# A change to a kernel

A Trainium2 kernel in Tile. Each change is traced through the code before it is run; then its result is given, and at the end why.

## The inputs

From the reference program:

~~~python
D_MODEL = 1024
BATCH = 1
SEQ = 512
DEPTH = 1
CHUNK = 64
H_A = 8
D_A = 64
H_I = 4
D_I = 64
TOPK_MAX = 256
SPARSE_Q_BLOCK = 32
H_B = 4
D_B = 64
DENSE_Q_BLOCK = 128
D_FF = ((8 * D_MODEL + 3 * 256 - 1) // (3 * 256)) * 256
RMS_EPS = 1e-6
MASK_VALUE = -1e30
W_QA = H_A * D_A
W_KA = H_A * D_A
W_VA = H_A * D_A
W_QB = H_B * 2 * D_B
W_KB = H_B * 2 * D_B
W_VB = H_B * 2 * D_B
W_QI = H_I * D_I
W_KI = D_I
W_WI = H_I
W_G = 2 * D_MODEL
_WIDTHS = [W_QA, W_KA, W_VA, W_QB, W_KB, W_VB, W_QI, W_KI, W_WI, W_G]
SPLITS = [int(v) for v in np.cumsum(_WIDTHS)[:-1]]
W_IN = int(sum(_WIDTHS))
kernel_name = 'hybrid_dsa_diffattn_gated_block'
_drawn_inputs = setup_inputs
def setup_inputs(seed: int = 0) -> dict:
    key = jax.random.key(seed)
    ks = jax.random.split(key, 24)
    f32 = jnp.float32
    def w(k, shape, fan_in, gain=1.0):
        return jax.random.normal(k, shape, f32) * (gain * fan_in ** -0.5)
    def g(k, n):
        return 1.0 + 0.02 * jax.random.normal(k, (DEPTH, n), f32)
    return {
        'x': jax.random.normal(ks[0], (BATCH, SEQ, D_MODEL), f32),
        'c': jax.random.normal(ks[1], (BATCH, D_MODEL), f32),
        'w_ada': w(ks[2], (DEPTH, D_MODEL, 6 * D_MODEL), D_MODEL, 0.5),
        'b_ada': 0.02 * jax.random.normal(ks[3], (DEPTH, 6 * D_MODEL), f32),
        'norm1_g': g(ks[4], D_MODEL),
        'w_in': w(ks[5], (DEPTH, D_MODEL, W_IN), D_MODEL),
        'qn_a': g(ks[6], D_A),
        'kn_a': g(ks[7], D_A),
        'qn_b': g(ks[8], D_B),
        'kn_b': g(ks[9], D_B),
        'lam_q1': 0.1 * jax.random.normal(ks[10], (DEPTH, D_B), f32),
        'lam_k1': 0.1 * jax.random.normal(ks[11], (DEPTH, D_B), f32),
        'lam_q2': 0.1 * jax.random.normal(ks[12], (DEPTH, D_B), f32),
        'lam_k2': 0.1 * jax.random.normal(ks[13], (DEPTH, D_B), f32),
        'subln_g': g(ks[14], 2 * D_B),
        'w_up_a': w(ks[15], (DEPTH, H_A * D_A, D_MODEL), H_A * D_A),
        'w_up_b': w(ks[16], (DEPTH, H_B * 2 * D_B, D_MODEL), H_B * 2 * D_B),
        'w_o': w(ks[17], (DEPTH, D_MODEL, D_MODEL), D_MODEL),
        'norm2_g': g(ks[18], D_MODEL),
        'w_ff1': w(ks[19], (DEPTH, D_MODEL, D_FF), D_MODEL),
        'w_ff3': w(ks[20], (DEPTH, D_MODEL, D_FF), D_MODEL),
        'w_ff2': w(ks[21], (DEPTH, D_FF, D_MODEL), D_FF),
    }
def setup_inputs(seed=0):
    import zlib
    import numpy as np
    out = dict(_drawn_inputs(seed))
    spreads = {}
    factors = {'norm1_g': 4.969,
     'qn_a': 8.0,
     'kn_a': 8.0,
     'qn_b': 8.0,
     'kn_b': 8.0,
     'lam_q1': 200.0,
     'lam_k1': 2.677,
     'lam_q2': 47.8,
     'lam_k2': 8.863,
     'subln_g': 24.622,
     'norm2_g': 8.0}
    for name, (base, spread) in spreads.items():
        noise = np.random.default_rng([zlib.crc32(name.encode()), seed]).standard_normal(out[name].shape)
        drawn = base * np.exp(spread * noise) if base else spread * noise
        out[name] = __import__('jax').numpy.asarray(drawn.astype(out[name].dtype))
    for name, factor in factors.items():
        out[name] = (out[name] * factor).astype(out[name].dtype)
    return out
~~~

## The kernel

This version passes the check below. Parts that the changes do not touch are left out, as marked.

~~~python
import heapq
from contextlib import ExitStack, contextmanager
import numpy as np
import concourse.bass as bass
import concourse.tile as tile
from concourse import bass_isa, mybir
from concourse._compat import with_exitstack
F32 = mybir.dt.float32
BF16 = mybir.dt.bfloat16
F32R = mybir.dt.float32r
AF = mybir.ActivationFunctionType
ALU = mybir.AluOpType
AX = mybir.AxisListType
P = 128
S = 512
D = 1024
DFF = 2816
NB = 4
EPS = 1e-6
LAMBDA_INIT = 0.2
MASKED = -3.0e38
TAKEN = -3.4e38
BIG = 1.0e30
A_SLOPE = [2.0 ** -(h + 1) for h in range(8)]
B_SLOPE = [2.0 ** -(2 * (h + 1)) for h in range(4)]
C_T, C_SC, N_CST = 0, 512, 520
V_BS, V_BH, V_G1, V_BS2, V_BH2, V_G2, V_QA, V_KA, V_QB, V_KB, V_SUB, V_CC, V_EYE = 0, 8, 16, 24, 32, 40, 48, 49, 50, 51, 52, 53, 61
N_VEC = 61 + P
QUADS = ["qb0", "kb0", "vb0", "qb1", "kb1", "vb1", "qa0", "ka0", "va0", "qa1", "ka1", "va1"]
QCOL = {"qa": 0, "ka": 512, "va": 1024, "qb": 1536, "kb": 2048, "vb": 2560}
PROG = """scores s8 g0 qb1 vb0 B1 vb1 B0 g3 qa0 g13 g12 kb1 ka0 s9 s8 s9 B2 va0 s99 s8 qa1 g10 B3 g8 ka1 A2 A0 A3 va1
A1 l2 A4 A6 l2 g2 g9 g5 A5 l2 A7 u0 g1 l2 u1 k1 g11 k1 g14 k1 g7 k1 g15 k1 u2 k1 u3 k1 g4 k1 g6 u4 u5 u6 u7 l99 k99"""
PROG = PROG.split()
NP, FD = 8, 1
def _units():
    u = [("p", k) for k in range(8)]
    for w in PROG:
        if w in QUADS:
            u += [(w, 0), (w, 1)]
        elif w[0] == "g":
            u.append(("g", int(w[1:])))
        elif w[0] == "u":
            u.append(("up", int(w[1:])))
    u += [("o", k, h) for h in range(2) for k in range(4)]
    for j in range(22):
        u += [("f1", j), ("f3", j)]
    for k in range(NP):
        u += [("fe", k), ("fo", k)]
    for k in range(NP):
        u += [("go", k), ("gt", k)]
    u += [("f2", j) for j in range(2 * NP, 22)]
    return u
UNITS = _units()
UIX = {u: i for i, u in enumerate(UNITS)}
def _consts():
    c = np.zeros((P, N_CST), np.float32)
    p = np.arange(P)[:, None]
    u = np.arange(S)[None, :]
    t = np.abs(p + 384 - u).astype(np.float32)
    t[0:64, 448:512] = BIG
    c[:, C_T:C_T + S] = t
    for j in range(4):
        c[0:64, C_SC + j] = -0.125 / A_SLOPE[2 * j]
        c[64:128, C_SC + j] = -0.125 / A_SLOPE[2 * j + 1]
        c[:, C_SC + 4 + j] = -0.125 / B_SLOPE[j]
    return c
def _pack(inp):
    f = {k: np.asarray(v) for k, v in inp.items()}
    w_in = f["w_in"][0]
    def stat(w):
        k = w.shape[0] // P
        return w.reshape(k, P, w.shape[1]).transpose(1, 0, 2).reshape(P, -1)
    wun = np.zeros((len(UNITS), P, 1024), np.float32)
    for i, u in enumerate(UNITS):
        if u[0] == "p":
            w = w_in[128 * u[1]:128 * u[1] + 128]
            w = np.concatenate([w[:, 3072:3396], w[:, 1536:1792], w[:, 2048:2304]], axis=1)
        elif u[0] in QUADS:
            c = QCOL[u[0][:2]] + 256 * int(u[0][2])
# ... lines 80 to 83 left out
        elif u[0] == "up":
            c = slice(128 * u[1], 128 * u[1] + 128)
            w = np.concatenate([stat(f["w_up_a"][0][:, c]), stat(f["w_up_b"][0][:, c])], axis=1)
        elif u[0] == "o":
# ... lines 88 to 103 left out
    def tcol(i):
        return sec[i].T.reshape(8, P, 1024)
# ... lines 106 to 108 left out
    def col(v):
        return v.reshape(8, P).T
# ... lines 111 to 116 left out
    for c, n in ((V_QA, "qn_a"), (V_KA, "kn_a"), (V_QB, "qn_b"), (V_KB, "kn_b")):
        vec[:, c] = np.tile(f[n][0], 2)
# ... lines 119 to 132 left out
W_MOVE, L_MOVE, S_MOVE = 250, -200, -100
ON_DVE = ('f1', 'f3', 'f2', 'p', 'o', 'up') + tuple(('g', j) for j in (14, 7, 15, 4, 6))
NRAW, NW, NT = 4, 3, 36
DMA_LAG = 2000.0
PE_SLACK = 300.0
FS = 2
DUP_POOL = ('kb0', 'kb1', 'ka0')
HA = 4, 4, 4, 1
XS = (0, 1, 2)
ADA_TAG = "pt"
PC, XE, IB, H_MOVE, GT = 4, 4, 8, 40, 1
LA = 2
NS, NSX, NPT = 4, 6, 4
AI = (0, 1, 2, 3)
BI = (0, 1, 2, 3)
class Ref:
    def __init__(self, v, chain=(), key=None):
        self.v, self.chain, self.key = v, chain, key
    def _add(self, f):
        return Ref(self.v, self.chain + (f,), self.key)
    def __getitem__(self, k):
        return self._add(lambda t: t[k])
    def rearrange(self, p, **kw):
        return self._add(lambda t: t.rearrange(p, **kw))
    def spread(self, shape, axis=None):
        if axis is None:
            return self._add(lambda t: t.to_broadcast(shape))
        return self._add(lambda t: t.unsqueeze(axis).to_broadcast(shape))
    def r(self):
        return self._add(lambda t: t.bitcast(F32R))
    def half(self):
        return self._add(lambda t: t.bitcast(BF16))
    def k(self, key):
        return Ref(self.v, self.chain, key)
    def get(self):
        t = self.v.real()
        for f in self.chain:
            t = f(t)
        return t
class Buf(Ref):
    def __init__(self, pool, tag, shape, name):
        super().__init__(self)
        self.pool, self.tag, self.shape, self.name = pool, tag, shape, name
        self.tile = None
        self.writes, self.reads, self.left = {}, {}, 0
    def real(self):
        if self.tile is None:
            self.tile = self.pool.tile(self.shape, F32, name=self.name, tag=self.tag)
        return self.tile
def _hits(table, key):
    if key is None:
        return [o for l in table.values() for o in l]
    if isinstance(key, frozenset):
        return [o for k in key for o in table.get(k, [])] + table.get(None, [])
    return table.get(key, []) + table.get(None, [])
class Op:
    __slots__ = ("eng", "cost", "fn", "need", "then", "bufs", "new", "prio", "ready", "end", "lat", "start", "last", "seq", "table", "port")
class Order:
    HOP, FREE = 70.0, 200.0
    HOPS = {("PE", "PE"): 0, ("PE", "ACT"): 197, ("PE", "DVE"): 196, ("ACT", "ACT"): 153, ("ACT", "DVE"): 131, ("ACT", "PE"): 230,
            ("ACT", "POOL"): 159, ("DVE", "DVE"): 127, ("DVE", "ACT"): 128, ("DVE", "PE"): 256, ("DVE", "POOL"): 155,
            ("POOL", "DVE"): 60, ("POOL", "POOL"): 100, ("POOL", "PE"): 200, ("POOL", "ACT"): 100}
    BANKS = "mm", "sb", "tb"
    FIFO = ("raw", "whi", "wlo", "h", "m", "sx", "pt", "sb")
    def __init__(self):
        self.ops, self.shift = [], 0
    def op(self, eng, cost, fn, r=(), w=(), lat=0.0, also=(), after=(), table=None, port=False):
        o = Op()
        o.eng, o.cost, o.fn, o.lat = eng, cost, fn, lat
        o.prio = len(self.ops) + self.shift
        o.then, o.ready, o.end, o.last, o.seq = [], 0.0, None, None, len(self.ops)
        o.table, o.port = table, port
        deps, bufs = set(after), {}
        for x in r:
            deps.update(_hits(x.v.writes, x.key))
# ... lines 208 to 217 left out
        for x in w:
            if x.key is None:
                x.v.writes, x.v.reads = {None: [o]}, {}
            else:
                for k in x.key if isinstance(x.key, frozenset) else (x.key,):
                    x.v.writes[k] = [o]
                    x.v.reads.pop(k, None)
        deps.discard(o)
        o.need = len(deps)
# ... lines 227 to 236 left out
    def moved(self, d):
        self.shift += d
        yield
        self.shift -= d
    def plan(self, slots):
# ... lines 242 to 244 left out
        for o in self.ops:
            for b in o.bufs:
                if b.tag in line and id(b) not in seen:
                    seen.add(id(b))
                    line[b.tag].append((o.prio, id(b)))
# ... lines 250 to 260 left out
        while heap:
            now = heap[0][0]
            while heap and heap[0][0] <= now:
                _, _, what, o = heapq.heappop(heap)
                if what == "ready":
                    heapq.heappush(ready[o.eng], (o.prio, len(out), id(o), o))
                elif what == "done":
                    for b in o.bufs:
                        b.left -= 1
                        if b.left == 0 and b.tag in free:
                            free[b.tag] += 1
            for e in engs:
# ... lines 273 to 276 left out
                while ready[e]:
                    x = heapq.heappop(ready[e])
                    new = {}
                    for b in x[3].bufs:
                        if id(b) not in taken and b.tag in free:
                            new[b.tag] = new.get(b.tag, 0) + 1
                    late = any(b.tag in line and id(b) not in taken and line[b.tag][-1] != id(b) for b in x[3].bufs)
                    if late or (e == "DVE" and x[3].port and port > now):
                        held.append(x)
                        continue
# ... lines 287 to 296 left out
                for b in pick.bufs:
                    if id(b) not in taken:
# ... lines 299 to 301 left out
                        if b.tag in line:
                            line[b.tag].pop()
                at[e] = now + pick.cost
                if pick.port:
                    if port > now:
                        at[e] += port - now
                    port = at[e]
                if pick.table is not None and pick.table != table:
                    table = pick.table
                    at[e] += 1290.0
# ... lines 312 to 315 left out
                n += 1
                heapq.heappush(heap, (pick.end + (self.HOP if e == "DMA" else self.FREE), n, "done", pick))
                n += 1
                for d in pick.then:
                    x = pick.end + self.HOPS.get((e, d.eng), self.HOP)
                    if d.eng == "PE" and e in ("ACT", "DVE", "POOL"):
                        x += PE_SLACK
                    if x > d.ready:
# ... lines 324 to 332 left out
    def issue(self, slots):
        for o in self.plan(slots)[0]:
            o.fn()
@with_exitstack
def _body(ctx: ExitStack, tc: tile.TileContext, a, out):
    nc = tc.nc
    G = Order()
    pools, slots = {}, {}
    def pool(tag, shape, bufs, space=None):
        kw = {} if space is None else {"space": space}
        pools[tag] = (ctx.enter_context(tc.tile_pool(name="p" + tag, bufs=bufs, **kw)), shape)
        slots[tag] = bufs
    def new(tag, name):
        p, shape = pools[tag]
        return Buf(p, tag, shape, name)
    def pair(tag, name):
        if tag in ("m", "pt"):
            b = new(tag, name)
            return b[:, 0:512].k(0), b[:, 512:1024].k(1)
        return new(tag, name), new(tag, name)
    cpool = ctx.enter_context(tc.tile_pool(name="const", bufs=1))
    def const(n, name):
        return Buf(cpool, name, [P, n], name)
# ... lines 356 to 361 left out
    pool("s", [P, 512], NS)
    pool("sx", [P, 512], NSX)
    pool("pt", [P, 1024], NPT)
    pool("sm", [P, 16], 24)
    pool("mm", [P, 512], 4, bass.MemoryType.PSUM)
    pool("sb", [P, 512], 2, bass.MemoryType.PSUM)
    pool("tb", [P, 512], 2, bass.MemoryType.PSUM)
    exps = []
    def g(x):
        return x.get() if isinstance(x, Ref) else x
    def refs(*xs):
        return [x for x in xs if isinstance(x, Ref)]
    def act(o, i, n, f=AF.Copy, bias=None, scale=1.0, accum=None, also=(), after=()):
        def fn():
            if f == AF.Copy and bias is None and not isinstance(scale, Ref) and scale == 1.0:
                nc.scalar.copy(g(o), g(i))
            elif f == AF.Copy and bias is None:
                nc.scalar.mul(g(o), g(i), g(scale))
            else:
                kw = {}
                if bias is not None:
                    kw["bias"] = g(bias)
                if accum is not None:
                    kw["accum_out"] = g(accum)
                nc.scalar.activation(g(o), g(i), f, scale=g(scale), **kw)
        table = f if f in (AF.Exp, AF.Sigmoid, AF.Silu) else None
        k, psum = len(refs(bias, scale, accum)), isinstance(i.v, Bank)
        op = G.op("ACT", (52 if psum else 94) + 0.833 * n + 93 * k, fn, refs(i, bias, scale), refs(o, accum), also=also,
                  after=exps if f == AF.Sigmoid else after, table=table)
        if f == AF.Exp:
            exps.append(op)
        return op
    def dve(n, fast, fn, r, w, k=0, two=()):
        G.op("DVE", 69 + (0.52 if fast else 1.04) * n + 61 * k, fn, refs(*r), refs(*w),
             port=bool(two) and not any(isinstance(x.v, Bank) for x in two))
    def sub(o, i, j, n):
        dve(n, False, lambda: nc.vector.tensor_sub(g(o), g(i), g(j)), (i, j), (o,), two=(i, j))
    def add(o, i, j, n):
        dve(n, False, lambda: nc.vector.tensor_add(g(o), g(i), g(j)), (i, j), (o,), two=(i, j))
    def mul(o, i, j, n):
        dve(n, False, lambda: nc.vector.tensor_mul(g(o), g(i), g(j)), (i, j), (o,), two=(i, j))
    def ts(o, i, s1, op0, n, s2=None, op1=None, fast=True):
        kw = {} if op1 is None else {"op1": op1}
        dve(n, fast, lambda: nc.vector.tensor_scalar(g(o), g(i), g(s1), g(s2), op0=op0, **kw), (i, s1, s2), (o,), len(refs(s1, s2)),
            (i,) if fast else ())
    def stt(o, i, s, j, op0, op1, n):
        dve(n, False, lambda: nc.vector.scalar_tensor_tensor(g(o), g(i), g(s), g(j), op0=op0, op1=op1), (i, s, j), (o,), len(refs(s)), (i, j))
    def padd(o, i, j, n):
        G.op("POOL", 147 + 2.106 * n, lambda: nc.gpsimd.tensor_add(g(o), g(i), g(j)), refs(i, j), refs(o), port=True)
    def ttr(o, i, j, scale, init, op0, op1, acc, n):
        dve(n, False, lambda: nc.vector.tensor_tensor_reduce(g(o), g(i), g(j), scale, init, op0, op1, g(acc)), (i, j), (o, acc), two=(i, j))
    def rsum(o, i, n):
        dve(n, False, lambda: nc.vector.tensor_reduce(g(o), g(i), axis=AX.X, op=ALU.add), (i,), (o,))
    def recip(o, i, n):
        dve(8 * n, False, lambda: nc.vector.reciprocal(g(o), g(i)), (i,), (o,))
    def rpow(o, i, m):
        G.op("POOL", 300 + 165 * m, lambda: nc.gpsimd.tensor_tensor(g(o), g(i), g(mhalf[:, 0:1].spread([P, m])), op=ALU.pow),
             refs(i, mhalf), refs(o))
    def rstd(ssq, n, m):
        v, r = new("sm", "v")[:, 0:m], new("sm", "r")[:, 0:m]
        if n == 1:
            ts(v, ssq, EPS, ALU.add, m)
        else:
            ts(v, ssq, 1.0 / n, ALU.mult, m, EPS, ALU.add)
        rpow(r, v, m)
        return r
    def cp(o, i, n):
        return act(o.r(), i, n)
    def sb(o, i, hi, n):
        sub(o.r(), i, hi, n)
    def psub(o, i, hi, n):
        G.op("POOL", 147 + 2.106 * n, lambda: nc.gpsimd.tensor_sub(g(o.r()), g(i), g(hi)), (i, hi), (o,), port=True)
    def dma(o, src, kb, q="SP"):
        eng = {"SP": nc.sync, "ACT": nc.scalar, "POOL": nc.gpsimd}[q]
        G.op("DMA", max(300, kb * 2.55), lambda: eng.dma_start(g(o), src), (), (o,), lat=DMA_LAG)
    class Bank(Buf):
        def __init__(self, name, tag="mm"):
            super().__init__(pools[tag][0], tag, pools[tag][1], name)
            self.count = 0
        def mm(self, ap, lhsT, rhs, n):
            i = self.count
            self.count += 1
            G.op("PE", max(107, 13.4 + n / 2.4),
                 lambda: nc.tensor.matmul(g(ap), g(lhsT.r()), g(rhs.r()), start=i == 0, stop=i == self.count - 1), refs(lhsT, rhs), (ap,))
        def three(self, ap, wh, wl, mh, ml, n):
            self.mm(ap, wh, mh, n)
            self.mm(ap, wh, ml, n)
            self.mm(ap, wl, mh, n)
        def two(self, ap, q, qs, k, kl, ks, n):
            self.mm(ap, q[:, qs], k[:, ks], n)
            self.mm(ap, q[:, qs], kl[:, ks], n)
        def tr(self, ap, in_, idt):
            G.op("PE", 109, lambda: nc.tensor.transpose(g(ap), g(in_), g(idt)), refs(in_, idt), (ap,))
# ... lines 455 to 475 left out
    def split(u):
        if u not in raws:
            load(u)
        if u[0] in ("fe", "go"):
            return
        if u[0] == "fo":
            e, o = raws.pop(("fe", u[1]))[0], raws.pop(u)[0]
            (e0, e1), (o0, o1) = ([x[:, 512 * h:512 * h + 512].k(h) for h in range(2)] for x in (e, o))
            sub(e1, e1, e0, 512)
            sub(o1, o1, e1, 512)
            sub(o0, o0, o1, 512)
            for v, x in ((("fe", u[1]), e), (u, o)):
                hi, lo = new("whi", "whi"), new("wlo", "wlo")
                cp(hi, x, 1024)
                sb(lo, x, hi, 1024)
                splits[v] = (hi, lo)
            return
        if u[0] == "gt":
            o, t = raws.pop(("go", u[1]))[0], raws.pop(u)[0][:, 0:512]
            sub(t, o[:, 512:1024], t, 512)
            for v, x, n in ((("go", u[1]), o, 1024), (u, t, 512)):
                hi, lo = new("whi", "whi")[:, :n], new("wlo", "wlo")[:, :n]
                cp(hi, x, n)
                sb(lo, x, hi, n)
                splits[v] = (hi, lo)
            return
        t, n = raws.pop(u)
        if u[0] == "f2" and u[1] >= 19:
            hi, lo = ([new("t", "f2") for _ in range(2)] for _ in range(2))
            for h in range(2):
                cp(hi[h], t[:, 512 * h:512 * h + 512], 512)
                sb(lo[h], t[:, 512 * h:512 * h + 512], hi[h], 512)
            splits[u] = hi, lo
            return
        hi = new("whi", "whi")
        if u[0] == "p":
            lo = new("wlo", "wlo")
            for x, c, m in ((n, slice(324, 836), 512), (t, slice(0, 324), 324)):
                cp(hi[:, c].k(m), x, m)
                (sb if "p" in ON_DVE else psub)(lo[:, c].k(m), x, hi[:, c].k(m), m)
            splits[u] = (hi, lo)
            return
        cp(hi[:, :n], t[:, :n], n)
        lo = new("wlo", "wlo")
        (sb if u[0] in ON_DVE or u in ON_DVE else psub)(lo[:, :n], t[:, :n], hi[:, :n], n)
        splits[u] = (hi, lo)
    def ahead(upto):
        upto = min(upto, len(UNITS))
        while nxt[0] < upto:
            u = UNITS[nxt[0]]
            with G.moved(-W_MOVE if nxt[0] > 16 else 0):
                (split_o if u[0] == "o" else split)(u)
            nxt[0] += 1
    def take(u):
        ahead(UIX[u] + 1 + (LA if u[0] != "p" or u[1] > 6 else 0))
        return splits.pop(u)
# ... lines 532 to 539 left out
    warm = new("sm", "warm")
    act(warm[0:1, 0:1], ones[0:1, 0:1], 1, AF.Silu)
    for h in range(2):
        b = Bank("cs", "tb")
        G.op("PE", 860, lambda b=b, h=h: nc.tensor.matmul(g(b), g(ones[0:1, :]), g(crow[0:1, 512 * h:512 * h + 512]), start=True, stop=True),
             (ones, crow), (b,))
        act(cs[:, 512 * h:512 * h + 512].k(h), b, 512, AF.Silu)
    dma(vec, a["vec"], 95)
    xr_ = {}
    for two in ((0, 1), (2, 3)):
        q, j = new("sm", "ssq"), [new("s", "junk").half() for _ in range(2)]
        act(j[0], xs[two[0]], 1024, AF.Square, scale=1.0 / 32, accum=q[:, 0:1].k(0))
        ttr(j[1], xs[two[1]], xs[two[1]], 1.0 / 1024, 0.0, ALU.mult, ALU.add, q[:, 1:2].k(1), 1024)
        r = rstd(q[:, 0:2], 1, 2)
        for i in range(2):
            xr_[two[i]] = r[:, i:i + 1]
    def scale_x(t):
        if t in XS:
            act(xs[t], xs[t], 1024, scale=xr_[t])
        else:
            ts(xs[t], xs[t], xr_[t], ALU.mult, 1024)
# ... lines 561 to 566 left out
    def one(c, j):
        return c[:, j:j + 1].k(j)
    def ada_col(s, cb):
        for i in range(2):
            w = new("raw" if s or i else ADA_TAG, "raw")
            dma(w, a["adat"][s][cb][i], 512)
            ttr(w, w, cs, 1.0, 0.0, ALU.mult, ALU.add, one(mcol, 16 * s + 2 * cb + i), 1024)
        k = 16 * s + 2 * cb
        bh, gn = ((V_BH, V_G1), (V_BH2, V_G2))[s]
        c = 8 * s + cb
        stt(one(acol, c), one(mcol, k), bs1[:, c:c + 1], vec[:, gn + cb:gn + cb + 1], ALU.add, ALU.mult, 1)
        add(one(hcol, c), one(mcol, k + 1), vec[:, bh + cb:bh + cb + 1], 1)
    hh, hl = new("h", "hh"), new("h", "hl")
    def hs_(x, k, n0=0, n1=512):
        if k == 0:
            w = 512 // PC
            return x[:, k, n0:n1].k(frozenset((0, p) for p in range(PC) if n0 < p * w + w and n1 > p * w))
        return x[:, k, n0:n1].k(k)
    def make_h(cb):
        b, f = Bank("xT", "tb"), new("t", "xT")
        pieces = PC if cb == 0 else 1
        n = 512 // pieces
        for p in range(pieces):
            for t in range(p * NB // pieces, (p + 1) * NB // pieces):
                b.tr(b[:, t * P:(t + 1) * P].k(p), xs[t][:, cb * P:(cb + 1) * P], ident)
            c = slice(p * n, p * n + n)
            act(f[:, c].k(p), b[:, c].k(p), n, AF.Identity, bias=one(hcol, cb), scale=one(acol, cb))
            h, l = (x[:, cb, c].k((0, p) if cb == 0 else cb) for x in (hh, hl))
            cast = cp(h, f[:, c].k(p), n)
            sb(l, f[:, c].k(p), h, n)
        return cast
    def stat_mm(bank, w, k, c=None, m=128, n0=0, n1=512, key=None):
        c = k * P if c is None else c
        ws = slice(c, c + m)
        bank.three(bank[:m, 0:n1 - n0], w[0][:, ws].k(key), w[1][:, ws].k(key), hs_(hh, k, n0, n1), hs_(hl, k, n0, n1), n1 - n0)
    def quad_mm(banks, w, k, t, w0=None, key=None):
        bank = banks[t // 2]
        c = (t % 2) * 256
        w0 = (k % 4) * 256 if w0 is None else w0
        ws = slice(w0, w0 + 256)
        n0 = t * P
        bank.three(bank[:, c:c + 256], hs_(hh, k, n0, n0 + P), hs_(hl, k, n0, n0 + P), w[0][:, ws].k(key), w[1][:, ws].k(key), 256)
    gk, gtmp, sub8 = const(8, "gk"), const(2, "gtmp"), const(1, "sub8")
    def make_gains():
        mul(gtmp[:, 0:1], vec[:, V_QA:V_QA + 1], vec[:, V_KA:V_KA + 1], 1)
        mul(gtmp[:, 1:2], vec[:, V_QB:V_QB + 1], vec[:, V_KB:V_KB + 1], 1)
        ts(gk[:, 0:4], cst[:, C_SC:C_SC + 4], gtmp[:, 0:1], ALU.mult, 4)
        ts(gk[:, 4:8], cst[:, C_SC + 4:C_SC + 8], gtmp[:, 1:2], ALU.mult, 4)
        ts(sub8, vec[:, V_SUB:V_SUB + 1], 1.0 - LAMBDA_INIT, ALU.mult, 1)
    store = {}
    HALF = slice(0, 64), slice(64, 128)
    def stack(out, b, n):
        for e in range(2):
            x = HALF[e]
            cp(out[e][x, :n].k(0), b[x, :n], n)
        for e in range(2):
            x, y = HALF[e], HALF[1 - e]
            sb(out[e][y, :n].k(1), b[x, :n], out[e][x, :n].k(0), n)
    def pcopy(o, i, n):
        G.op("POOL", 72 + 0.95 * n, lambda: nc.gpsimd.tensor_copy(g(o.r()), g(i.r())), refs(i), refs(o))
    def pzero(o, n, after):
        G.op("POOL", 72 + 0.82 * n, lambda: nc.gpsimd.memset(g(o), 0.0), (), (o,), after=after)
    def quad_out(name, banks):
        kind, br, n = name[0], name[1], int(name[2])
        if kind == "v":
            tl = []
            if br == "a":
                tl = [new("t", "va").rearrange("p (h x) -> p h x", h=4) for _ in range(NB)]
                src = [banks[t // 2][:, (t % 2) * 256:(t % 2) * 256 + 256].rearrange("p (h x) -> p h x", h=4) for t in range(NB)]
                for q in range(2):
                    for t in (2 * q, 2 * q + 1):
                        cp(tl[t][:, :, 0:64], src[t], 256)
                    for t in (2 * q, 2 * q + 1):
                        sb(tl[t][:, :, 64:128], src[t], tl[t][:, :, 0:64], 256)
            else:
                for q in range(2):
                    h, l = new("t", "vbh"), new("t", "vbl")
                    cp(h, banks[q], 512)
                    sb(l, banks[q], h, 512)
                    tl.append((h, l))
            store[name] = tl
# ... lines 648 to 650 left out
        for q in range(2):
            sq = new("s", "sq")
            squared = act(sq, banks[q], 512, AF.Square, also=out[0] + out[1])
            rsum(ssq[:, 8 * q:8 * q + 8].k(q), sq.rearrange("p (a b) -> p a b", b=64), 512)
        r = rstd(ssq, 64, 16)
# ... lines 656 to 662 left out
        for pr in range(2):
            b = Bank("qkT", "tb")
            for t in range(NB):
                c = (t % 2) * 256 + pr * P
# ... lines 667 to 669 left out
            else:
                c = 2 * n + pr + (4 if br == "b" else 0)
                for e in range(2):
                    x, y = HALF[e], HALF[1 - e]
                    gc = gk[x, c:c + 1]
                    act(out[pr][e][x, :].k(0).r(), b[x, :], 512, scale=gc)
                    if name in DUP_POOL:
                        pcopy(out[pr][e][y, :].k(1), out[pr][e][x, :].k(0), 512)
                    else:
                        act(out[pr][e][y, :].k(1).r(), b[x, :], 512, scale=gc)
                for e in range(2):
                    x, gc = HALF[e], gk[HALF[e], c:c + 1]
# ... lines 682 to 686 left out
    def gate_out(j, b):
        gates[j] = new("t", "gate")
        act(gates[j], b, 512)
    def quad(name):
        banks = [Bank(name), Bank(name)]
        for k2 in range(2):
            w = take((name, k2))
            for t in range(NB):
                for k in range(4):
                    quad_mm(banks, w, 4 * k2 + k, t)
        quad_out(name, banks)
    nlam = const(1, "nlam")
    def make_lam():
        lj, l2, l3 = new("s", "lj"), new("sm", "l2"), new("sm", "l3")
        ttr(lj[:, 0:64], lamv[:, 0:64], lamv[:, 64:128], 1.0, 0.0, ALU.mult, ALU.add, l2[:, 0:1], 64)
        ttr(lj[:, 0:64], lamv[:, 128:192], lamv[:, 192:256], 1.0, 0.0, ALU.mult, ALU.add, l2[:, 1:2], 64)
        act(l3[:, 0:2], l2[:, 0:2], 2, AF.Exp)
        sub(nlam, l3[:, 1:2], l3[:, 0:1], 1)
        ts(nlam, nlam, LAMBDA_INIT, ALU.subtract, 1)
    for cb in range(8):
        ada_col(0, cb)
        if cb == 7:
# ... lines 709 to 711 left out
            make_gains()
            act(csc, vec[:, V_CC:V_CC + 8], 8, AF.Silu, after=(cast,))
        w = take(("p", cb))
        if cb == 0:
# ... lines 716 to 718 left out
        if cb == 0:
            bi = [Bank("idx", x) for x in ("sb", "sb", "tb")]
            bq, bk = [Bank("qb0"), Bank("qb0")], [Bank("kb0"), Bank("kb0")]
            idle = Bank("idle", "tb")
            with G.moved(60):
                for _ in range(13):
                    G.op("PE", 500, lambda: nc.tensor.matmul(g(idle[:, 0:256]), g(cs[:, 0:P]), g(cs[:, 0:256]), start=True, stop=True),
                         (cs,), (idle,))
        def index_mm():
            stat_mm(bi[2], w, cb, c=256, m=68, key=324)
            stat_mm(bi[0], w, cb, c=0, n0=128, key=324)
            stat_mm(bi[1], w, cb, c=128, n0=128, key=324)
# ... lines 731 to 741 left out
    for e in range(2):
        cp(kih[HALF[e]].k((0, e)), bi[2][0:64, :], 512)
    sb(kil[0:64].k(0), bi[2][0:64, :], kih[0:64].k((0, 0)), 512)
    cp(kil[64:128].k(1), kil[0:64].k(0), 512)
    for j in range(2):
        for e in range(2):
            x, s = HALF[e], slice(384 * e, 384 * e + 384)
            cp(qit[j][x, s].k((0, e)), bi[j][x, 0:384], 384)
        for e in range(2):
            x, y, s = HALF[e], HALF[1 - e], slice(384 * e, 384 * e + 384)
            sb(qit[j][y, s].k((1, e)), bi[j][x, 0:384], qit[j][x, s].k((0, e)), 384)
    wit = new("s", "wit")
    act(wit[64:68, :], bi[2][64:68, :], 512)
    bw = Bank("wi", "tb")
    for i in range(1, NB):
        bw.tr(bw[:, 4 * i:4 * i + 4], wit[64:68, i * P:(i + 1) * P], ident[64:68, 64:68])
    wi = const(16, "wi")
    act(wi[:, 4:16], bw[:, 4:16], 12)
    make_lam()
    m1, m2 = new("m", "sc"), new("m", "sc")
    sc = [None, m1[:, 0:256].k(1), m1[:, 256:640].k(2), m2[:, 0:512]]
    dist = [toep[:, 384:512]] + sc[1:]
    def scores(i):
        n = P * (i + 1)
        for h in range(4):
            b = Bank("score", "sb")
            e = h % 2
            c = 384 * e + (i - 1) * P
            q, qs = qit[h // 2], slice(c, c + P)
            b.mm(b[:, :n], q[:, qs].k(frozenset(((0, e), (1, e)))), kih[:, 0:n].k(frozenset(((0, 0), (0, 1)))), n)
            b.mm(b[:, :n], q[:, qs].k(frozenset(((0, e), (1, e)))), kil[:, 0:n], n)
            r = b
            act(r[:, :n], b[:, :n], n, AF.Relu)
            w = wi[:, 4 * i + h:4 * i + h + 1]
            if h == 0:
# ... lines 777 to 781 left out
    def select_round(i):
        m8 = new("sm", "m8")[:, 0:8]
        n = P * (i + 1)
        s = sc[i]
        dve(n, False, lambda: nc.vector.max(g(m8), g(s)), (s,), (m8,))
        dve(n, False, lambda: nc.vector.match_replace(g(s), g(m8), g(s), TAKEN), (m8, s), (s,))
    def select_end(i):
        n = P * (i + 1)
        ts(sc[i], sc[i], TAKEN, ALU.not_equal, n, BIG, ALU.mult)
        padd(sc[i], sc[i], toep[:, 384 - P * i:512], n)
    def att_exp(q, k, e, i, d, slope, sums):
        n = P * (i + 1)
        b = Bank("S", "sb")
        qs = slice(i * P, (i + 1) * P)
        b.two(b[:, :n], q[e], qs, k[e], k[2 + e], slice(0, n), n)
        s, nm = new("sx", "sx"), new("sm", "nm")[:, 0:1]
        ttr(s[:, :n], b[:, :n], d, slope, 3.0e38, ALU.add, ALU.min, nm, n)
        act(s[:, :n], s[:, :n], n, AF.Exp, bias=nm, scale=-1.0, accum=sums)
        return s
    def place(kb, i):
        if kb == 0:
            return 0, i * P
        if kb == 1:
            return 1, (i - 1) * P
        if kb == 2:
            return 2, (i - 2) * P
        return 1, 384
    def transposed(ps):
        his, los = [], []
        for bn, n in ((0, 512), (1, 512), (2, 256)):
            b = Bank("PT", "tb")
            for i in range(NB):
                for kb in range(i + 1):
                    pb, c = place(kb, i)
                    if pb == bn:
                        b.tr(b[:, c:c + P], ps[i][:, kb * P:(kb + 1) * P], ident)
            h, l = pair("pt", "pt")
            cp(h[:, :n], b[:, :n], n)
            sb(l[:, :n], b[:, :n], h[:, :n], n)
            his.append(h)
            los.append(l)
        return his, los
    yt = {}
    def head_b(h):
# ... lines 826 to 828 left out
        for i in range(NB):
# ... lines 830 to 835 left out
            mul(ra[:, 1:2].k(1), ra[:, 1:2], nlam, 1)
            act(pm[0][:, :nn], pm[0][:, :nn], nn, scale=ra[:, 0:1].k(0))
            if i in BI:
                act(pm[1][:, :nn], pm[1][:, :nn], nn, scale=ra[:, 1:2])
                padd(pm[0][:, :nn], pm[1][:, :nn], pm[0][:, :nn], nn)
            else:
                stt(pm[0][:, :nn], pm[1][:, :nn], ra[:, 1:2], pm[0][:, :nn], ALU.mult, ALU.add, nn)
            ps.append(pm[0])
        his, los = transposed(ps)
        ot = Bank("PVb", "tb")
        for kb in range(NB):
            bn, c = place(kb, kb)
            w = S - kb * P
            vh, vl = v[kb // 2]
            vs = slice((kb % 2) * 256 + pr * P, (kb % 2) * 256 + pr * P + P)
            ot.three(ot[:, kb * P:512], vh[:, vs], vl[:, vs], his[bn][:, c:c + w], los[bn][:, c:c + w], w)
        os = new("s", "os")
        ts(os, ot, 2.0 ** 66, ALU.min, 512, -2.0 ** 66, ALU.max, fast=False)
        o = Bank("oT", "tb")
        for i in range(NB):
            o.tr(o[:, i * P:(i + 1) * P], os[:, i * P:(i + 1) * P], ident)
        sq, ss, v4, r0 = new("s", "osq"), new("sm", "oss")[:, 0:4], new("sm", "ov")[:, 0:4], new("sm", "or")[:, 0:4]
        for i in range(NB):
            act(sq[:, i * P:(i + 1) * P].k(i), o[:, i * P:(i + 1) * P], P, AF.Square, scale=2.0 ** -40, accum=ss[:, i:i + 1].k(i))
        ts(v4, ss, 2.0 ** 48, ALU.min, 4, 2.0 ** 73, ALU.mult)
        ts(v4, v4, EPS, ALU.add, 4)
        rpow(r0, v4, 4)
        stt(r0, ss, 2.0 ** 48, r0, ALU.is_lt, ALU.mult, 4)
        yn = new("s", "yn")
        mul(yn.rearrange("p (a b) -> p a b", b=P), o.rearrange("p (a b) -> p a b", b=P), r0.spread([P, 4, P], 2), 512)
        b = Bank("yT", "tb")
        for t in range(NB):
            b.tr(b[:, t * P:(t + 1) * P], yn[:, t * P:(t + 1) * P], ident)
        yh, yl = new("t", "ybh"), new("t", "ybl")
        act(yh.r(), b, 512, scale=sub8)
        stt(yl.r(), b, sub8, yh, ALU.mult, ALU.subtract, 512)
        yt["b", h] = (yh, yl)
    yfull = {}
    def head_a(h):
        n, pr = h // 4, (h % 4) // 2
        q, k, v = store[f"qa{n}"][pr], store[f"ka{n}"][pr], store[f"va{n}"]
        rows = slice(64 * (h % 2), 64 * (h % 2) + 64)
        sums, ra = new("sm", "asum"), new("sm", "ara")
        ps = [att_exp(q, k, h % 2, i, dist[i], A_SLOPE[h], sums[:, i:i + 1].k(i)) for i in range(NB)]
        recip(ra[:, 0:4], sums[:, 0:4], 4)
        for i in range(NB):
# ... lines 882 to 884 left out
            else:
                act(ps[i][:, :nn], ps[i][:, :nn], nn, scale=ra[:, i:i + 1])
        his, los = transposed(ps)
        o = Bank("PVa", "tb")
        for pt in (his, los):
            for kb in range(NB):
                bn, c = place(kb, kb)
                w = S - kb * P
                o.mm(o[:, kb * P:512], v[kb][:, h % 4, :], pt[bn][:, c:c + w], w)
        low = new("s", "ylow")
        act(low[0:64, :], o[64:128, :], 512)
        if h % 2 == 0:
            yfull[h // 2] = new("s", "yfull")
        yf = yfull[h // 2]
        add(yf[rows, :].k(h % 2), o[0:64, :], low[0:64, :], 512)
        if h % 2 == 1:
            yh, yl = new("t", "yah"), new("t", "yal")
            cp(yh, yf, 512)
            sb(yl, yf, yh, 512)
            yt["a", h // 2] = (yh, yl)
    def gate(j):
        w = take(("g", j))
        b = Bank("gate", "tb" if j == 0 and GT else "mm")
        for k in range(8):
            stat_mm(b, w, k)
        gate_out(j, b)
    merged = {}
    def up(m):
        wh, wl = take(("up", m))
        bs = []
        for i, br in enumerate("ab"):
            b = Bank("up")
            for k in range(4):
                yh, yl = yt[br, k]
                c = slice((4 * i + k) * P, (4 * i + k + 1) * P)
                b.three(b, wh[:, c], wl[:, c], yh, yl, 512)
            bs.append(b)
        for i in range(2):
            gt = gates[m + 8 * i]
            act(gt, gt, 512, AF.Sigmoid)
            mul(gt, bs[i], gt, 512)
        ga, gb = gates[m], gates[m + 8]
        add(ga, ga, gb, 512)
        h, l = new("t", "mh"), new("t", "ml")
        cp(h, ga, 512)
        sb(l, ga, h, 512)
        merged[m] = (h, l)
    accs = {}
    def ada_row(s, k):
# ... lines 934 to 942 left out
        if k == 7:
            gb = new("m", "gbc")
            h, l = new("whi", "acch"), new("wlo", "accl")
            cp(h, acc, 1024)
            sb(l, acc, h, 1024)
            for e in range(2):
                c = slice(512 * e, 512 * e + 512)
                b = Bank("acc", "tb")
                b.mm(b, ones, h[:, c], 512)
                b.mm(b, ones, l[:, c], 512)
                act(gb[:, c].k(e), b, 512)
            accs[s] = gb
    rounds = [(i, r) for i in range(1, NB) for r in range(17)]
    def select(n):
        for _ in range(n):
            if rounds:
                i, r = rounds.pop(0)
                with G.moved(S_MOVE):
                    if r < 16:
                        select_round(i)
                    else:
                        select_end(i)
    late, late2 = [("r", 0, k) for k in range(8)], [("c", 1, cb) for cb in range(8)]
    last = [("r", 1, k) for k in range(8)]
    def ada_late(n):
        for _ in range(n):
            if late:
                k, s, j = late.pop(0)
                with G.moved(L_MOVE):
                    if k == "c":
                        ada_col(1, j)
                    else:
                        ada_row(s, j)
    def ada_cols(n):
        for _ in range(n):
            if late2:
                with G.moved(L_MOVE):
                    ada_col(1, late2.pop(0)[2])
    ohl = {}
    onum = [0]
    def split_o(u):
        load(u)
        t, _ = raws.pop(u)
        _, k, h = u
        if u in (("o", 0, 0), ("o", 1, 0)):
            raws[u] = (t, 1024)
            split(u)
            hi, lo = splits.pop(u)
            for kk in range(2):
                ohl[2 * k + kk, h] = (hi[:, kk * 512:kk * 512 + 512], lo[:, kk * 512:kk * 512 + 512])
            return
        for kk in range(2):
            i = onum[0]
            onum[0] += 1
            tag = "pt" if i < 4 else ("sx" if i < 7 else "t")
            hi, lo = pair(tag, "wo")
            cp(hi, t[:, kk * 512:kk * 512 + 512], 512)
            (sb if "o" in ON_DVE else psub)(lo, t[:, kk * 512:kk * 512 + 512], hi, 512)
            ohl[2 * k + kk, h] = (hi, lo)
    for w in PROG:
        if w in QUADS:
            quad(w)
        elif w == "scores":
            for i in range(1, NB):
                scores(i)
        else:
            {"s": select, "A": head_a, "B": head_b, "g": gate, "u": up, "l": ada_late, "k": ada_cols}[w[0]](int(w[1:]))
    ahead(UIX[("o", 3, 1)] + 1)
    h2h, h2l = new("h", "h2h"), new("h", "h2l")
    x2 = {}
    for t in range(NB):
        xr = new("m", "xr")
        dma(xr, a["x"][t * P:(t + 1) * P, :], 512)
        ss, s1 = new("sm", "x2s"), new("sm", "x2q")
        for h in range(2):
            b = Bank("wo", "mm")
            for k in range(8):
                mh, ml = merged[k]
                ts_ = slice(t * P, (t + 1) * P)
                oh, ol = ohl[k, h]
                b.three(b, mh[:, ts_], ml[:, ts_], oh, ol, 512)
            xn = new("t", "x2")
            hs = slice(512 * h, 512 * h + 512)
            mul(xn, b, accs[0][:, hs], 512)
            add(xn, xn, xr[:, hs].k(h), 512)
            x2[t, h] = xn
            act(xr[:, hs].k(h), xn, 512, AF.Square, accum=ss[:, h:h + 1].k(h))
        add(s1[:, 0:1], ss[:, 0:1], ss[:, 1:2], 1)
        r = rstd(s1[:, 0:1], 1024, 1)
        xm = new("m", "xm")
        def part(x, h):
            return x[:, 512 * h:512 * h + 512].k(frozenset((h, c) for c in range(4)))
        for h in range(2):
            ts(part(xm, h), x2[t, h], r, ALU.mult, 512)
        for h in range(2):
            b = Bank("h2T", "tb")
            for c in range(4):
                cb = 4 * h + c
                b.tr(b[:, c * P:(c + 1) * P], xm[:, cb * P:(cb + 1) * P].k((h, c)), ident)
            for c in range(4):
                cb = 4 * h + c
                o, i = xm[:, cb * P:(cb + 1) * P].k((h, c)), b[:, c * P:(c + 1) * P]
                if c < HA[t]:
                    act(o, i, P, AF.Identity, bias=one(hcol, 8 + cb), scale=one(acol, 8 + cb))
                else:
                    ts(o, i, one(acol, 8 + cb), ALU.mult, P, one(hcol, 8 + cb), ALU.add, fast=False)
            src = part(xm, h).rearrange("p (c x) -> p c x", c=4)
            dh = h2h[:, 4 * h:4 * h + 4, t * P:(t + 1) * P].k((t, h))
            dl = h2l[:, 4 * h:4 * h + 4, t * P:(t + 1) * P].k((t, h))
            cp(dh, src, 512)
            sb(dl, src, dh, 512)
    fs = {}
    fz = [new("t", "fz") for _ in range(NP)]
    fy = [new("t", "fy") for _ in range(NP)]
    fn = [new("t", "fn") for _ in range(NP)]
    fm = [new("t", "fm") for _ in range((NP + 1) // 2)]
    early = [("pt", "m"), ("m", "m"), ("t", "t")]
    ftags = ["sx"] * (NSX // 2) + ["pt"] * (NPT - 1)
    fa = {}
    def form(k):
        f11, f22 = (fz[k][:, 256 * h:256 * h + 256].k(h) for h in range(2))
        f12, f21 = (fy[k][:, 256 * h:256 * h + 256].k(h) for h in range(2))
        s1, s2 = (fn[k][:, 256 * h:256 * h + 256].k(h) for h in range(2))
        c = 256 * (k % 2)
        add(s1, f21, f22, 256)
        sub(s2, s1, f11, 256)
        sub(f21, f11, f21, 256)
        sub(fm[k // 2][:, c:c + 256].k(k % 2), f12, s2, 256)
    def parts(x, h, l, after=()):
        act(h.r(), x, 512, after=after)
        sb(l, x, h, 512)
        return h, l
    def split_first(k, his, los):
        fa[k] = [parts(x, h, l) for x, h, l in zip((fz[k], fn[k]), his, los)]
    late = last
    ffw, ffb = {}, {}
    def ff_mm(j, n0, n1):
        if j not in ffw:
            ffw[j] = take(("f1", j)), take(("f3", j))
            ffb[j] = Bank("ff1"), Bank("ff3")
        for b, w in zip(ffb[j], ffw[j]):
            for k in range(8):
                ks = slice(k * P, (k + 1) * P)
                hk = [x[:, k, n0:n1] for x in (h2h, h2l)]
                if n1 < 512:
                    hk = [x.k(frozenset((t, k // 4) for t in range(n1 // P))) for x in hk]
                b.three(b[:, n0:n1], w[0][:, ks], w[1][:, ks], hk[0], hk[1], n1 - n0)
    for j in range(FS):
        ff_mm(j, 0, 256)
    for j in range(22):
        if j >= 6:
            ada_late(1)
        ff_mm(j, 256 if j < FS else 0, 512)
        b1, b3 = ffb[j]
        s = new("s", "silu")
        act(s, b1, 512, AF.Silu)
        k = j // 2
        if k >= NP:
            mul(s, b3, s, 512)
            h, l = pair(ftags[j - 2 * NP], "f")
            cp(h, s, 512)
            sb(l, s, h, 512)
            fs[j] = (h, l)
            continue
        for h in range(2):
            z = (fz if h == j % 2 else fy)[k]
            c = slice(256 * h, 256 * h + 256)
            mul(z[:, c].k(h), b3[:, c], s[:, c], 256)
        if j % 2:
            form(k)
            if k < len(early):
                split_first(k, *(pair(x, "fh") for x in early[k]))
    more = [x[:, i, :].k(i) for x in (new("h", "fh"), new("h", "fh")) for i in range(8)]
    pa, pc = [Bank("ff2a") for _ in range(2)], [Bank("ff2c") for _ in range(2)]
    pb, pd = [Bank("ff2b", "sb") for _ in range(2)], [Bank("ff2d", "tb") for _ in range(2)]
    def prods(banks, hl_, c0, w, n0):
        hi, lo = hl_
        for i, b in enumerate(banks):
            c = slice(c0 + i * P, c0 + i * P + P)
            b.three(b, hi[:, c], lo[:, c], w[0][:, n0:n0 + 512], w[1][:, n0:n0 + 512], 512)
    for k in range(NP):
        we, wo_ = take(("fe", k)), take(("fo", k))
        if len(early) <= k + FD < NP:
            split_first(k + FD, (more.pop(0), more.pop(0)), (new("t", "fl"), new("t", "fl")))
        z, n = fa[k]
        todo = [(pa, z, 0, we, 0), (pc, n, 0, we, 512), (pb, n, 256, wo_, 512), (pd, z, 256, wo_, 0)]
        if k == NP - 1:
            todo[1:3] = todo[2:0:-1]
        for x in todo:
            prods(*x)
    ue, uv, uw = [], [], []
    for i in range(2):
        e, v, w = new("t", "ue"), new("t", "uv"), new("t", "uw")
        done = act(e, pa[i], 512)
        add(v, pb[i], e, 512)
        add(w, pc[i], v, 512)
        add(v, pd[i], v, 512)
        ue.append(e)
        uv.append(v)
        uw.append(w)
    pg, pe, pf = [Bank("ff2g") for _ in range(2)], [Bank("ff2e") for _ in range(2)], [Bank("ff2f", "sb") for _ in range(2)]
    for k in range(NP):
        y = parts(fy[k], more.pop(0) if more else new("t", "fh"), new("t", "fl"), (done,))
        if k % 2 == 0:
            m = parts(fm[k // 2], new("t", "fh"), new("t", "fl"), (done,))
        wo_, wt = take(("go", k)), take(("gt", k))
        prods(pg, y, 0, wo_, 0)
        prods(pe, m, 256 * (k % 2), wo_, 512)
        prods(pf, y, 256, wt, 0)
    ob = {}
    def rest_of(u, t, h):
        mul(u, u, accs[1][:, 512 * h:512 * h + 512], 512)
        add(x2[t, h], u, x2[t, h], 512)
    for i in range(2):
        x = new("t", "ux")
        add(x, pf[i], uw[i], 512)
        add(uv[i], pf[i], uv[i], 512)
        ob[i, 0], ob[i, 1], ob[2 + i, 0], ob[2 + i, 1] = pg[i], pe[i], Bank("ff2", "tb"), Bank("ff2", "sb")
        for u, t, h in ((ue[i], i, 0), (uw[i], i, 1), (uv[i], 2 + i, 0), (x, 2 + i, 1)):
            rest_of(u, t, h)
    NK = 2 * NP
    ws = {}
    for j in range(NK, 22):
        ws[j] = [x if isinstance(x, list) else (x[:, 0:512], x[:, 512:1024]) for x in take(("f2", j))]
    for t in range(NB):
        for h in range(2):
            ts_ = slice(t * P, (t + 1) * P)
            b = ob[t, h]
            halves = ((0, 256), (256, 512)) if (t, h) == (NB - 1, 1) else ((0, 512),)
            for n0, n1 in halves:
                n, c = n1 - n0, slice(n0, n1)
                gs, rest = accs[1][:, 512 * h + n0:512 * h + n1], x2[t, h][:, c]
                if n0:
                    b, c = Bank("ff2"), slice(0, n)
                for j in range(NK, 22):
                    b.three(b[:, c], fs[j][0][:, ts_], fs[j][1][:, ts_], *(x[h][:, n0:n1] for x in ws[j]), n)
                o = new("s", "out")[:, 0:n]
                mul(o, b[:, c], gs, n)
                add(o, o, rest, n)
                q = nc.sync if h == 0 or n0 else nc.scalar
                G.op("DMA", max(460, 1.44 * n),
                     lambda o=o, q=q, t=t, d0=512 * h + n0, n=n: q.dma_start(out[t * P:(t + 1) * P, d0:d0 + n], g(o)), (o,), (), lat=2000.0)
    with tc.manual_schedule():
        G.issue(slots)
def kernel(**inputs):
    import concourse.bacc as _bacc
    from concourse.bass_utils import run_bass_kernel_spmd as _run
    nc = _bacc.Bacc("TRN2", target_bir_lowering=False, num_devices=1)
    arrays = {f"in_{k}": v for k, v in _pack(inputs).items()}
    a = {k[3:]: nc.dram_tensor(k, v.shape, mybir.dt.from_np(v.dtype), kind="ExternalInput").ap() for k, v in arrays.items()}
    out = nc.dram_tensor("out_y", (S, D), F32, kind="ExternalOutput").ap()
    with tile.TileContext(nc) as tc:
        _body(tc, a, out)
    r = _run(nc, [arrays], core_ids=[0])
    return r.results[0]["out_y"].reshape(1, S, D)
~~~

## The check

Each version is built for the chip and then run in the instruction-level simulator with its race detector on. The run must end, and the outputs must be finite and agree with the reference within bounds. A version can fail by a data race, a semaphore race, a deadlock, NaN or inf, wrong values, a read of memory that it has not written, or a refusal by the build. The simulator fills memory that was never written with NaN and refuses most reads of bytes that still belong to an earlier tile. Tile gives a tile its slot at its first write; tiles of one tag take their slots in the order in which the code first writes them, while other ready work may be reordered; a deadlock over slots is found when the kernel is built.

## Change 1, to the kernel above

~~~diff
--- before.py
+++ after.py
@@ -31,7 +31,7 @@
 PROG = """scores s8 g0 qb1 vb0 B1 vb1 B0 g3 qa0 g13 g12 kb1 ka0 s9 s8 s9 B2 va0 s99 s8 qa1 g10 B3 g8 ka1 A2 A0 A3 va1
 A1 l2 A4 A6 l2 g2 g9 g5 A5 l2 A7 u0 g1 l2 u1 k1 g11 k1 g14 k1 g7 k1 g15 k1 u2 k1 u3 k1 g4 k1 g6 u4 u5 u6 u7 l99 k99"""
 PROG = PROG.split()
-NP, FD = 8, 1
+NP, FD, FY = 9, 1, 3
 def _units():
     u = [("p", k) for k in range(8)]
     for w in PROG:
@@ -1014,13 +1014,14 @@
         xr = new("m", "xr")
         dma(xr, a["x"][t * P:(t + 1) * P, :], 512)
         ss, s1 = new("sm", "x2s"), new("sm", "x2q")
+        bw = [Bank("wo", "mm") for _ in range(2)]
+        ts_ = slice(t * P, (t + 1) * P)
+        for k, h in [(k, h) for h in range(2) for k in range(8)] if t else [(k, h) for ks in (range(7), (7,)) for h in range(2) for k in ks]:
+            mh, ml = merged[k]
+            oh, ol = ohl[k, h]
+            bw[h].three(bw[h], mh[:, ts_], ml[:, ts_], oh, ol, 512)
         for h in range(2):
-            b = Bank("wo", "mm")
-            for k in range(8):
-                mh, ml = merged[k]
-                ts_ = slice(t * P, (t + 1) * P)
-                oh, ol = ohl[k, h]
-                b.three(b, mh[:, ts_], ml[:, ts_], oh, ol, 512)
+            b = bw[h]
             xn = new("t", "x2")
             hs = slice(512 * h, 512 * h + 512)
             mul(xn, b, accs[0][:, hs], 512)
@@ -1056,9 +1057,9 @@
     fy = [new("t", "fy") for _ in range(NP)]
     fn = [new("t", "fn") for _ in range(NP)]
     fm = [new("t", "fm") for _ in range((NP + 1) // 2)]
-    early = [("pt", "m"), ("m", "m"), ("t", "t")]
-    ftags = ["sx"] * (NSX // 2) + ["pt"] * (NPT - 1)
-    fa = {}
+    early = [("pt", "m"), ("m", "m"), ("pt", "pt")]
+    ftags = ["sx"] * (NSX // 2) + ["pt"]
+    fa, fb = {}, {}
     def form(k):
         f11, f22 = (fz[k][:, 256 * h:256 * h + 256].k(h) for h in range(2))
         f12, f21 = (fy[k][:, 256 * h:256 * h + 256].k(h) for h in range(2))
@@ -1068,9 +1069,10 @@
         sub(s2, s1, f11, 256)
         sub(f21, f11, f21, 256)
         sub(fm[k // 2][:, c:c + 256].k(k % 2), f12, s2, 256)
-    def parts(x, h, l, after=()):
-        act(h.r(), x, 512, after=after)
-        sb(l, x, h, 512)
+    def parts(x, h, l, after=(), n=512):
+        x, h, l = x[:, 0:n], h[:, 0:n], l[:, 0:n]
+        act(h.r(), x, n, after=after)
+        sb(l, x, h, n)
         return h, l
     def split_first(k, his, los):
         fa[k] = [parts(x, h, l) for x, h, l in zip((fz[k], fn[k]), his, los)]
@@ -1124,6 +1126,8 @@
         we, wo_ = take(("fe", k)), take(("fo", k))
         if len(early) <= k + FD < NP:
             split_first(k + FD, (more.pop(0), more.pop(0)), (new("t", "fl"), new("t", "fl")))
+        if k >= FY and more:
+            fb[k - FY] = parts(fy[k - FY], more.pop(0), new("t", "fl"))
         z, n = fa[k]
         todo = [(pa, z, 0, we, 0), (pc, n, 0, we, 512), (pb, n, 256, wo_, 512), (pd, z, 256, wo_, 0)]
         if k == NP - 1:
@@ -1142,9 +1146,9 @@
         uw.append(w)
     pg, pe, pf = [Bank("ff2g") for _ in range(2)], [Bank("ff2e") for _ in range(2)], [Bank("ff2f", "sb") for _ in range(2)]
     for k in range(NP):
-        y = parts(fy[k], more.pop(0) if more else new("t", "fh"), new("t", "fl"), (done,))
+        y = fb[k] if k in fb else parts(fy[k], new("t", "fh"), new("t", "fl"), (done,))
         if k % 2 == 0:
-            m = parts(fm[k // 2], new("t", "fh"), new("t", "fl"), (done,))
+            m = parts(fm[k // 2], new("t", "fh"), new("t", "fl"), (done,), min(512, 256 * (NP - k)))
         wo_, wt = take(("go", k)), take(("gt", k))
         prods(pg, y, 0, wo_, 0)
         prods(pe, m, 256 * (k % 2), wo_, 512)
~~~

### Trace

1. The diff, hunk by hunk.
- Hunk 1: NP goes 8 to 9 and `FY = 3` is new. This touches UNITS (fe, fo, go, gt for k = 0..8, f2 for j = 18..21), the lengths of fz, fy, fn, fm, and NK = 18.
- Hunk 2: both "wo" banks (tag mm, 4 slots) are made before the h loop; for t = 0 the k = 7 matmuls of both halves come last.
- Hunk 3: `early[2]` moves from ("t","t") to ("pt","pt"); `ftags` becomes sx, sx, sx, pt; `fb` is new.
- Hunk 4: `parts` gets a width `n` and slices x, h, l.
- Hunk 5: fy[k-3] is split inside the first ff2 loop, hi from `more` (tag h), lo in a new "t" tile.
- Hunk 6: y is taken from `fb` where present; the fm split has width `min(512, 256 * (NP - k))`.

2. Unit count. Old: 4·8 + (22−16) = 38 ff2 units. New: 4·9 + (22−18) = 40. `wun` is sized by `len(UNITS)`. The lines of `_pack` that fill fe, fo, go, gt and f2 are left out, as is `load`.

3. Hunk 2, accumulation. For t = 0 the order is (0..6, h0), (0..6, h1), (7, h0), (7, h1). Each Bank keeps its own `count`, 24 matmuls, with `start=i == 0` and `stop=i == self.count - 1` evaluated at issue. The two groups are in two PSUM tiles. The Trainium skill, "PSUM — Partial Sum Buffer", states that `first_mm` clears bits only in the bank holding the output, so interleaving does not overwrite a partial sum. `ts_` is now set before its first use. Two of four mm slots are held at once, and each is freed by `mul(xn, b, accs[0][:, hs], 512)`, which depends on no further mm slot. All `ohl` entries exist once `ahead(UIX[("o", 3, 1)] + 1)` has run, before these matmuls.

4. The j loop. k = j // 2 is below 9 for j = 0..17, so fz[0..8], fy[0..8] get both halves. j = 18..21 index `ftags[0..3]`, four entries: in range. sx use: three pairs, 6 tiles against NSX = 6, as before.

5. Tag pt, 4 slots. Does it overflow? Old: early[0] 1 + ftags 3 = 4. New: early[0] 1 + early[2] 2 + j = 21 1 = 4. All four can be live together. The wo splits that held pt (`i < 4`) are freed after the wo matmuls, which precede. FIFO order follows first mention: j = 1, j = 5, j = 5, j = 21. Tag m keeps 3 from `early`.

6. `more` has 16 entries. Run of the first loop, with `3 <= k + 1 < 9` true for k = 2..7:
- k = 2: 2 popped, 14 left.
- k = 3: 2 + 1 (fb[0]), 11. k = 4: 8 (fb[1]). k = 5: 5 (fb[2]). k = 6: 2 (fb[3]).
- k = 7: split_first(8) pops 2, 0 left; `and more` stops the fb pop.
- k = 8: neither branch.
No pop from an empty list. fa[0..8] all exist: 0..2 early, 3..8 at k = 2..7. In the second loop fb covers 0..3 and k = 4..8 use `new("t", "fh")`.

7. Keys after slicing. `__getitem__` goes through `_add`, which keeps `self.key`, so `more` entries keep key i and pt halves keep keys 0 and 1. `h[:, 0:n]` on the 2-D view `x[:, i, :]` is a 512-column slice. For a Buf the slice has key None and `v` the Buf, equal to the old whole-tile dependence.

8. Early read of fy. `form(k)` last writes `sub(f21, f11, f21, 256)` into fy half 1; `parts` reads fy with key None and `_hits` returns all writers. The dropped `(done,)` was an ordering edge only; the data edge on `form` stays. The h tile write waits for a slot held by h2h/h2l, released after the last ff_mm, the same condition split_first(3) already has. Each added ACT copy is followed by a DVE `sub` that reads x and h, both tracked by Tile.

9. fm with odd NP. `(9 + 1) // 2 = 5` tiles. `form(8)` writes fm[4][:, 0:256] only. Is the unwritten half read? At k = 8, n = min(512, 256) = 256, so x, h, l are cut to 0:256. `prods(pe, m, 256 * (k % 2), ...)` has c0 = 0 and reads columns 0:128 and 128:256. For k = 0, 2, 4, 6, n = 512 and both halves are written by form(k), form(k+1). The `min` closes it.

10. f2 splits. `u[1] >= 19` goes to "t" tiles, 4 each for j = 19, 20, 21. Old whi holders: 16, 17, 18 = NW = 3. New: only j = 18, which relieves whi and wlo. `ws` handles both forms through `isinstance(x, list)`. The final loop extends pg, pe with j = 18..21 under the same counters.

11. Tag t, NT = 36 (the pool line is left out; the constant is printed). Does it deadlock? After the j loop: x2 8, fz 9, fy 9, fn 9, fm 5 = 40 tiles in total, above 36, so releases must be counted. The old total was 8+8+8+8+4 = 36 plus early[2]'s 4, less fz, fn 0..2 freed by their splits: 34. New: split_first(0..2) frees fz and fn 0..2 into pt and m, 6 tiles: 40 − 6 = 34, same as before. These splits need only pt and m slots and occur at j = 1, 3, 5.

12. First ff2 loop, t count. split_first(k+1) takes 2 lo tiles and frees fz, fn: net 0, peak 36 from 34 if both are taken before release; the pair is sequential, so 35 suffices. The fb split takes 1 and frees fy: net 0. The lo tiles of fa[k], k ≥ 3, are freed after prods(k). By the end all fz, fn and their lo are gone: x2 8 + fy or its lo 9 + fm 5 = 22. ue, uv, uw add 6: 28.

13. Second loop. fb[0..3] need no new tile; each fm split takes 2, frees 1, and frees 2 after two trips (the last one, at k = 8, after one). fy 4..8 take 2, free 1, then free 2. The f2 splits, 12 tiles, are traced by `ahead` with LA = 2 near k = 8, with priority 250 earlier. t is not in FIFO, so the planner may take them once the raw is loaded; raw is FIFO with 4 slots, so f2 19 loads only after the gt/go raws up to about ("gt", 7) are consumed, which wait on whi (3 slots). By then k ≥ 6 and live t is about 8 + 6 + fy 3 + fm 2 + splits 4 = 23, plus 12 = 35, falling as k advances. The old code at that point held a similar count. The slot test inside `plan` is left out; `plan` picks by free slots and issues in that order under `manual_schedule`.

14. Weighing. No printed line gives a certain fault. The half-written fm[4] is the riskiest new access and is closed by `min(512, 256 * (NP - k))`. The possible faults are a t-slot stall in the greedy plan (counts 34 to 36 of 36 in steps 11 to 13, each with a release that needs at most one free slot), and packing for NP = 9 in omitted lines. The forecast is a pass, with a slot deadlock as the first alternative.

Verdict before the run: it passes the check (chance of passing: 77 in 100).

### Result

The version passed the check. It also gave the right result on a Trainium2 chip.

## Why change 1 passed

A near version read memory that it had not written, or went out of bounds:

~~~text
RuntimeError: Attempt to read data for sbuf tensor fm_6424 (id: 983) accessed memory that's potentially conflicting with
  - fn_5382 (line 180, id: 843)
~~~

From that version to this one:

~~~diff
--- before.py
+++ after.py
@@ -1070,7 +1070,8 @@
         sub(f21, f11, f21, 256)
         sub(fm[k // 2][:, c:c + 256].k(k % 2), f12, s2, 256)
-    def parts(x, h, l, after=()):
-        act(h.r(), x, 512, after=after)
-        sb(l, x, h, 512)
+    def parts(x, h, l, after=(), n=512):
+        x, h, l = x[:, 0:n], h[:, 0:n], l[:, 0:n]
+        act(h.r(), x, n, after=after)
+        sb(l, x, h, n)
         return h, l
     def split_first(k, his, los):
@@ -1148,5 +1149,5 @@
         y = fb[k] if k in fb else parts(fy[k], new("t", "fh"), new("t", "fl"), (done,))
         if k % 2 == 0:
-            m = parts(fm[k // 2], new("t", "fh"), new("t", "fl"), (done,))
+            m = parts(fm[k // 2], new("t", "fh"), new("t", "fl"), (done,), min(512, 256 * (NP - k)))
         wo_, wt = take(("go", k)), take(("gt", k))
         prods(pg, y, 0, wo_, 0)
~~~

The exposed place is the last `fm` tile. With NP = 9 there are `(NP + 1) // 2` = 5 tiles, and `form(k)` writes only `fm[k // 2][:, c:c + 256]` with `c = 256 * (k % 2)`. No `form(9)` runs, so fm[4] holds columns 0:256 only; columns 256:512 keep the bytes of the slot's earlier owner in tag "t". With NP = 8, all four tiles got both halves, which protected the full-width `parts` call.

The near version called `parts(fm[k // 2], ...)` with `act(h.r(), x, 512, after=after)` on the whole tile. Its message names a read of `fm_6424` conflicting with `fn_5382`: an fm tile, likely fm[4], in a slot that an fn tile held before, likely one freed by `split_first`. The deciding rule is the check's, and the message shows it: most reads of bytes that still belong to an earlier tile are refused, and this read is one of them.

This version passes `min(512, 256 * (NP - k))`, which is 256 at k = 8, and `x, h, l = x[:, 0:n], h[:, 0:n], l[:, 0:n]` cuts all three operands. `prods(pe, m, 256 * (k % 2), wo_, 512)` then reads columns 0:128 and 128:256. No product uses the stale half, so the near version's output on a chip would likely be unaffected (not run).

The trace in hindsight. Step 9 decided it: the half-written fm[4], closed by the `min`. Step 12's "35 suffices" holds: each `sb` into a lo tile takes one t slot, and its end frees the `fz` or `fn` tile that it read, so from 34 live one free slot at a time is enough; the printed bound is 36. Step 14's "a release that needs at most one free slot" does not cover the fy and fm splits of the second loop, which take two t tiles (hi and lo) before they free one, as step 13 says. Step 13's "about … = 23" was an estimate. Steps 2, 11 and 13 rested on left-out lines (`_pack`, `load`, the t pool, `plan`). The pass settles both open doubts: no t-slot deadlock at build, and correct packing for NP = 9.

To carry over. When a count of blocks that are packed two to a tile changes from even to odd, check that every read of the last tile is cut to the half that is written, including copies whose extra columns are never used.
